# A change to a kernel

A Trainium2 kernel in Tile. Each change is traced through the code before it is run; then its result is given, and at the end why.

## The inputs

From the reference program:

~~~python
D_MODEL = 1024
BATCH = 1
SEQ = 2048
DEPTH = 1
GRID_W = 64
CTX_LEN = 256
N_MIXERS = 3
EPS = 1e-6
D_FF = -(-8 * D_MODEL // (3 * 256)) * 256
D_RNN = (4 * D_MODEL // 3) // 256 * 256
LRU_BLOCK_W = 128
LRU_BLOCKS = D_RNN // LRU_BLOCK_W
LRU_C = 8.0
CONV_W = 4
CONV_LEFT = 2
NA_HEAD_DIM = 64
NA_HEADS = D_MODEL // NA_HEAD_DIM
WIN_ROWS = 8
WIN_COLS = 16
HG_DK = 128
HG_HEADS = D_MODEL // HG_DK
HG_DV = D_MODEL // HG_HEADS
HG_CHUNK = 64
kernel_name = 'hybrid_rglru_natten_hgrn2_prefix_trunk'
_drawn_inputs = setup_inputs
def setup_inputs(seed: int = 0) -> dict:
    key = jax.random.key(seed)
    ks = iter(jax.random.split(key, 32))
    def nrm(shape, scale):
        return scale * jax.random.normal(next(ks), shape, jnp.float32)
    n_a, n_b, n_c = [len(range(kind, DEPTH, N_MIXERS)) for kind in range(N_MIXERS)]
    u = jax.random.uniform(next(ks), (n_a, 2, D_RNN), jnp.float32, 0.9, 0.999)
    s = u ** (1.0 / LRU_C)
    inp = {}
    inp['x'] = nrm((BATCH, SEQ, D_MODEL), 1.0)
    inp['c'] = nrm((BATCH, D_MODEL), 1.0)
    inp['ctx'] = nrm((BATCH, CTX_LEN, D_MODEL), 1.0)
    inp['c_ctx'] = nrm((D_MODEL,), 1.0)
    inp['mod_w'] = nrm((DEPTH, D_MODEL, 6 * D_MODEL), D_MODEL ** -0.5)
    inp['mod_b'] = nrm((DEPTH, 6 * D_MODEL), 0.02)
    inp['norm_mix_g'] = 1.0 + nrm((DEPTH, D_MODEL), 0.02)
    inp['norm_ffn_g'] = 1.0 + nrm((DEPTH, D_MODEL), 0.02)
    inp['ffn_w_gu'] = nrm((DEPTH, D_MODEL, 2 * D_FF), D_MODEL ** -0.5)
    inp['ffn_w_down'] = nrm((DEPTH, D_FF, D_MODEL), D_FF ** -0.5)
    inp['lru_w_in'] = nrm((n_a, D_MODEL, 2 * D_RNN), D_MODEL ** -0.5)
    inp['lru_conv_w'] = nrm((n_a, CONV_W, D_RNN), CONV_W ** -0.5)
    inp['lru_conv_b'] = nrm((n_a, D_RNN), 0.02)
    inp['lru_gate_w'] = nrm((n_a, 2, 2, LRU_BLOCKS, LRU_BLOCK_W, LRU_BLOCK_W), LRU_BLOCK_W ** -0.5)
    inp['lru_gate_b'] = nrm((n_a, 2, 2, D_RNN), 0.02)
    inp['lru_lambda'] = jnp.log(s) - jnp.log1p(-s)
    inp['lru_w_out'] = nrm((n_a, D_RNN, D_MODEL), D_RNN ** -0.5)
    inp['na_w_qkv'] = nrm((n_b, D_MODEL, 3 * D_MODEL), D_MODEL ** -0.5)
    inp['na_q_norm_g'] = 1.0 + nrm((n_b, NA_HEAD_DIM), 0.02)
    inp['na_k_norm_g'] = 1.0 + nrm((n_b, NA_HEAD_DIM), 0.02)
    inp['na_rpb'] = nrm((n_b, NA_HEADS, 2 * WIN_ROWS - 1, 2 * WIN_COLS - 1), 0.05)
    inp['na_w_o'] = nrm((n_b, D_MODEL, D_MODEL), D_MODEL ** -0.5)
    inp['hg_w_in'] = nrm((n_c, D_MODEL, 5 * D_MODEL), D_MODEL ** -0.5)
    inp['hg_lb_logits'] = nrm((DEPTH, D_MODEL), 0.1)
    inp['hg_norm_g'] = 1.0 + nrm((n_c, HG_DV), 0.02)
    inp['hg_w_o'] = nrm((n_c, D_MODEL, D_MODEL), D_MODEL ** -0.5)
    return inp
def setup_inputs(seed=0):
    import zlib
    import numpy as np
    out = dict(_drawn_inputs(seed))
    spreads = {}
    factors = {'ctx': 3.35, 'norm_mix_g': 3.055, 'norm_ffn_g': 8.0, 'lru_gate_b': 8.0}
    for name, (base, spread) in spreads.items():
        noise = np.random.default_rng([zlib.crc32(name.encode()), seed]).standard_normal(out[name].shape)
        drawn = base * np.exp(spread * noise) if base else spread * noise
        out[name] = __import__('jax').numpy.asarray(drawn.astype(out[name].dtype))
    for name, factor in factors.items():
        out[name] = (out[name] * factor).astype(out[name].dtype)
    return out
~~~

## The kernel

This version passes the check below. Parts that the changes do not touch are left out, as marked.

~~~python
import concourse.bass as bass
import concourse.tile as tile
from concourse import mybir
from concourse.masks import make_identity
F32 = mybir.dt.float32
F32R = mybir.dt.float32r
I32 = mybir.dt.int32
AF = mybir.ActivationFunctionType
ALU = mybir.AluOpType
PSUM = bass.MemoryType.PSUM
P = 128
D = 1024
KD = D // P
R = 1280
NB = R // P
FF = 2816
NF = FF // P
T = 2048
C = 512
NC_ = T // C
TC = 256
EPS = 1e-6
LRU_C = 8.0
LD = 10
KIND = dict(r="rec", g="gate", z="z")
ORDER = (
# ... lines 27 to 31 left out
class ByTag:
    def __init__(self, pools, groups):
        self.pool = {t: p for p, g in zip(pools, groups) for t in g}
    def tile(self, shape, dtype, *, tag, **kw):
        return self.pool[tag].tile(shape, dtype, tag=tag, **kw)
class Trunk:
    def __init__(self, tc, io):
        self.tc, self.nc, self.io = tc, tc.nc, io
        self.last_table = self.turn = self.after = None
    def table(self, ins):
        if self.last_table is not None:
            self.behind(ins, self.last_table)
        self.last_table = ins.ins.name
        return ins
    def in_turn(self, ins):
        if self.turn is not None:
            if self.turn:
                self.behind(ins, self.turn)
            self.turn = ins.ins.name
        return ins
    def behind(self, ins, name):
        self.tc.add_manual_dep(
            ins.ins, name, mybir.DependencyInfo(mybir.DependencyClass.NoSync, mybir.DependencyReason.DATA),
            reason="order within a queue")
    def act(self, out, in_, func, bias=0.0, scale=1.0):
        return self.table(self.nc.scalar.activation(out, in_, func, bias=bias, scale=scale))
    def split_w(self, raw, name, eng_h=None, eng_l=None):
        nc = self.nc
        n = raw.shape[-1]
        pool, b = (self.wp, 3) if n == 1024 else (self.te, 2)
        h = pool.tile([P, n], F32R, tag=f"wh{n}", name=f"wh_{name}", bufs=b)
        l = pool.tile([P, n], F32R, tag=f"wl{n}", name=f"wl_{name}", bufs=b)
        if eng_h == "v":
            nc.vector.tensor_copy(h, raw)
        else:
            self.in_turn(nc.scalar.copy(h, raw))
        (eng_l or nc.vector).tensor_tensor(out=l, in0=raw, in1=h.bitcast(F32), op=ALU.subtract)
        return h, l
    def unit(self, src, name, **kw):
        n = src.shape[-1]
        pool, b = (self.wp, 3) if n == 1024 else (self.te, 1)
        with self.tc.high_priority(offset=self.w_off):
            raw = pool.tile([P, n], F32, tag=f"raw{n}", name=f"raw_{name}", bufs=b)
            dma = self.nc.sync.dma_start(raw, src)
            self.last_raw = dma.ins.name
            if self.after:
                self.behind(dma, self.after)
            return self.split_w(raw, name, **kw)
    def mm3(self, ps, w, x, first, last, shared=False):
        mm = self.nc.tensor.matmul
        ins = mm(ps, w[0], x[0], start=first, stop=False, skip_group_check=shared)
        mm(ps, w[0], x[1], start=False, stop=False, skip_group_check=shared)
        mm(ps, w[1], x[0], start=False, stop=last, skip_group_check=shared)
        return ins
    def bank(self, name, n=C):
        t = self.pp.tile([P, C], F32, tag="ps", name=name, bufs=7)
        return t[:, :n]
    def rstd_of(self, ss, name):
        nc = self.nc
        n = ss.shape[-1]
        sm = lambda s, dt=F32: self.sp.tile([P, n], dt, tag=f"rs_{s}{n}", name=f"{name}_{s}", bufs=2)
# ... lines 93 to 97 left out
        for _ in range(3):
# ... lines 99 to 103 left out
    def spread(self, y, name):
        nc = self.nc
        n = y.shape[-1]
        diag = self.sp.tile([P, n, P], F32, tag="diag", name=f"{name}_diag", bufs=1)
        nc.vector.tensor_tensor(
            out=diag, in0=self.ident.unsqueeze(1).broadcast_to((P, n, P)),
            in1=y.unsqueeze(2).broadcast_to((P, n, P)), op=ALU.mult)
        ps = self.bank(f"{name}_bc", n * P)
        nc.tensor.matmul(ps, self.ones, diag.rearrange("p n t -> p (n t)"), start=True, stop=True)
        return ps
    def bc_sbuf(self, ps, name):
        n = ps.shape[-1]
        bc = self.sp.tile([P, C], F32, tag="bc", name=f"bc{name}", bufs=2)[:, :n]
        self.nc.scalar.copy(bc, ps)
        return bc
    def constants(self, first):
        nc, cp, io = self.nc, self.cp, self.io
        self.ident = cp.tile([P, P], F32, name="ident")
        make_identity(nc, self.ident)
        self.ones = cp.tile([P, P], F32, name="ones")
        nc.vector.memset(self.ones, 1.0)
        def load(key, shape):
            t = cp.tile(list(shape), F32, name=f"c_{key}")
            nc.sync.dma_start(t, io[key])
            return t
# ... lines 129 to 133 left out
        self.sc = cp.tile([P, KD, 2], F32, name="silu_c")
        self.act(self.sc, cc, AF.Silu)
        self.mb1 = cp.tile([P, 48], F32, name="mod_b1")
        nc.vector.tensor_scalar_add(self.mb1, self.mod_b, 1.0)
    def constants_rest(self):
        nc, cp, io = self.nc, self.cp, self.io
        def load(key, shape):
            t = cp.tile(list(shape), F32, name=f"c_{key}")
            nc.sync.dma_start(t, io[key])
            return t
        self.conv_w = load("conv_w", (P, NB, 4))
        self.conv_b = load("conv_b", (P, NB))
# ... lines 146 to 148 left out
        self.state = cp.tile([P, 2, NB], F32, name="state")
        self.halo = cp.tile([P, NB, 4], F32, name="halo")
        self.edge = cp.tile([P, NB, 3, 2], F32, name="edge")
    def decay(self):
        nc, cp, lam = self.nc, self.cp, self.lam
        v = nc.vector
        t = lambda s: cp.tile([P, 2 * NB], F32, name=f"sp_{s}")
# ... lines 156 to 171 left out
        self.c_a = cp.tile([P, 2, NB], F32, name="c_a")
        self.c_t = cp.tile([P, 2, NB], F32, name="c_t")
        v.tensor_scalar_mul(self.c_a.rearrange("p d n -> p (d n)"), p, -LRU_C)
        v.tensor_scalar_mul(self.c_t.rearrange("p d n -> p (d n)"), p, 0.5 * LRU_C)
    def mod_first(self):
        nc = self.nc
        self.A = self.cp.tile([P, KD, 2], F32, name="A_mix")
        self.B = self.cp.tile([P, KD, 2], F32, name="B_mix")
        z = self.wp.tile([P, KD, P], F32, tag="raw1024", name="mod_z", bufs=3)
        nc.gpsimd.memset(z, 0.0)
        st = self.te.tile([P, KD, P], F32R, tag="xtok", name="mod_st", bufs=1)
        nc.vector.tensor_copy(z[:, :, 0:2], self.sc)
        nc.vector.tensor_copy(st, z)
        nc.vector.tensor_tensor(out=st[:, :, 2:4], in0=self.sc, in1=st[:, :, 0:2].bitcast(F32), op=ALU.subtract)
        sel = self.cp.tile([P, 2], F32, name="sel")
        nc.vector.tensor_tensor(out=sel, in0=self.ident[:, 0:2], in1=self.ident[:, 2:4], op=ALU.add)
        self.mod_st, self.sel = st, sel
        self.sc_row = self.te.tile([P, D], F32, tag="row", name="silu_row", bufs=1)
# ... lines 190 to 192 left out
    def mod_quarter(self, q):
        nc, st, sel = self.nc, self.mod_st, self.sel
        ps = self.bank(f"ps_mod{q}")
        for k in range(KD):
            raw = self.tp.tile([P, C], F32, tag="i", name=f"raw_modf{q}_{k}", bufs=self.ni)
            self.last_mod = nc.sync.dma_start(raw, self.io["mod_f"][q, k]).ins.name
            tags, bufs = (("a", "a"), self.na) if k % 3 == 0 else (("uh", "ul"), self.nu)
            h, l = (self.te.tile([P, C], F32R, tag=tag, name=f"w{s}_modf{q}_{k}", bufs=bufs)
                    for s, tag in zip("hl", tags))
            nc.scalar.copy(h, raw)
            (nc.gpsimd if k % 3 == 0 else nc.vector).tensor_tensor(out=l, in0=raw, in1=h.bitcast(F32), op=ALU.subtract)
            for w in (h, l):
                nc.tensor.matmul(ps, st[:, k, :], w, start=(k == 0 and w is h), stop=(k == KD - 1 and w is l))
        rows = self.tp.tile([P, C], F32, tag="g", name=f"mod_rows{q}", bufs=2)
        nc.scalar.copy(rows, ps)
        pc = self.pp.tile([P, C], F32, tag="st", name=f"ps_modc{q}", bufs=1)[:, :8].rearrange("p (i s) -> p i s", s=2)
        for i in range(4):
            mm = nc.tensor.matmul(pc[:, i, :], rows[:, i * P : (i + 1) * P], sel,
                                  start=(i == 0), stop=(i == 3), skip_group_check=True)
        self.mod_done = mm.ins.name
        kb, part = (q // 2) * 4, q % 2
        ks = slice(kb, kb + 4)
        wide = lambda t: t.unsqueeze(2).broadcast_to((P, 4, 2))
        if part == 0:
            nc.vector.tensor_tensor(out=self.B[:, ks, :], in0=pc, in1=wide(self.mod_b[:, ks]), op=ALU.add)
        else:
            nc.vector.tensor_tensor(out=self.A[:, ks, :], in0=pc, in1=wide(self.mb1[:, KD + kb : KD + kb + 4]),
                                    op=ALU.add)
            ins = nc.vector.tensor_tensor(out=self.A[:, ks, :], in0=self.A[:, ks, :], in1=wide(self.g_mix[:, ks]),
                                          op=ALU.mult)
            self.scale_done = ins.ins.name
    def mod_rest(self, m):
        nc = self.nc
        if m == 2 * KD:
            self.modv = self.cp.tile([P, 32], F32, name="modv")
        raw = self.wp.tile([P, D], F32, tag="raw1024", name=f"raw_mod{m}", bufs=3)
# ... lines 229 to 235 left out
        if m == 5 * KD - 1:
            self.A2 = self.cp.tile([P, KD], F32, name="A_ffn")
            nc.vector.scalar_tensor_tensor(out=self.A2, in0=self.modv[:, 16:24], scalar=1.0,
                                           in1=self.g_ffn, op0=ALU.add, op1=ALU.mult)
    def norm1_load(self, seg, j):
        t0 = seg * C + j * P
        xt = self.te.tile([P, D], F32, tag="xtok", name=f"xtok{seg}_{j}", bufs=1)
        self.behind(self.nc.sync.dma_start(xt, self.io["x"][t0 : t0 + P]), self.last_raw)
        return xt
    def norm1_stats(self, seg, j, xt):
        nc = self.nc
        n = C // P
        if j == 0:
            self.ss = self.sp.tile([P, n], F32, tag=f"ss{n}", name=f"ss{seg}", bufs=2)
        self.behind(nc.scalar.activation(xt, xt, AF.Square, accum_out=self.ss[:, j : j + 1]), self.last_X)
        return self.rstd_of(self.ss, f"rstd{seg}") if j == n - 1 else None
    def first_loads(self, seg):
# ... lines 253 to 257 left out
        for k in range(0, KD, w):
            if seg < 0:
                t = self.te.tile([P, w, n], F32, tag="u", name=f"xc{k}", bufs=self.nu)
            else:
                t = self.tp.tile([P, w, n], F32, tag="r", name=f"x0_{k}", bufs=self.nr)
# ... lines 263 to 265 left out
    def first_stats(self, xs):
        nc = self.nc
        n0 = TC // P
        ps = self.bank("ss_first", n0 + C // P)
        for s, n, c0 in ((-1, TC, 0), (0, C, n0)):
            acc = self.tp.tile([P, C + 8], F32, tag="X", name=f"acc{s}", bufs=2)[:, :n]
            for k in range(KD):
                sq = acc
                if k:
                    sq = self.tp.tile([P, C], F32, tag="g", name=f"sq{s}_{k}", bufs=2)[:, :n]
# ... lines 276 to 282 left out
        return {-1: y[:, :n0], 0: y[:, n0:]}
    def first_scale(self, xs, bc, after=None):
        for x in xs:
            ins = self.nc.vector.tensor_tensor(out=x, in0=x, in1=bc, op=ALU.mult)
            if after:
                self.behind(ins, after)
    def norm1_apply(self, seg, bc, xs=None, ks=range(KD)):
# ... lines 290 to 293 left out
        for k in ks:
            if xs is None:
                xr = self.te.tile([P, C], F32, tag="xr", name=f"xr{seg}_{k}", bufs=3)
                dma = nc.sync.dma_start(xr, self.io["x_t"][seg][:, k, :])
                if self.after:
                    self.behind(dma, self.after)
            else:
                xr = xs[k]
            a, b = self.A[:, k, s : s + 1], self.B[:, k, s : s + 1]
            if xs is None:
                nc.vector.scalar_tensor_tensor(out=xr, in0=xr, scalar=a, in1=bc, op0=ALU.mult, op1=ALU.mult)
            else:
                nc.vector.tensor_scalar(out=xr, in0=xr, scalar1=a, scalar2=b, op0=ALU.mult, op1=ALU.add)
            if seg < 0:
                hl = self.hp.tile([P, 2, TC], F32R, tag="hx0", name=f"hc{k}", bufs=KD)
                h, l = hl[:, 0, :], hl[:, 1, :]
            else:
                ring = ("hx1", "hx0", "hx1", "hx1")[seg] if k < KD // 2 else ("hx1", "hx1", "hx0", "hx1")[seg]
                bufs = KD if ring == "hx0" else 2 * KD
                h = self.hp.tile([P, C], F32R, tag=ring, name=f"hh{seg}_{k}", bufs=bufs)
                l = self.hp.tile([P, C], F32R, tag=ring, name=f"hl{seg}_{k}", bufs=bufs)
            if xs is None:
                nc.scalar.activation(h, xr, AF.Identity, bias=b, scale=1.0)
                nc.vector.scalar_tensor_tensor(
                    out=l, in0=xr, scalar=b, in1=h.bitcast(F32), op0=ALU.add, op1=ALU.subtract)
            else:
                nc.scalar.copy(h, xr)
                (nc.gpsimd if seg < 0 else nc.vector).tensor_tensor(out=l, in0=xr, in1=h.bitcast(F32), op=ALU.subtract)
            out.append((h, l))
        return out
    def slot(self, tag, seg, n, w, dt=F32):
        if seg >= 0:
            return self.te.tile([P, C + 2], dt, tag=tag, name=f"{tag}{seg}_{n}", bufs=self.nu)[:, :w]
        if n % 2 == 0:
            self.packed[tag] = self.te.tile([P, 2, TC], dt, tag=tag, name=f"{tag}c_{n}", bufs=self.nu)
        return self.packed[tag][:, n % 2]
    def gate_slot(self, tag, seg, n, d, w):
        bufs = dict(r=self.nr, i=self.ni, a=self.na)[tag]
        if seg >= 0:
            return self.tp.tile([P, C + 2], F32, tag=tag, name=f"{tag}{seg}_{n}_{d}", bufs=bufs)[:, :w]
        if d == 0:
            self.packed[tag] = self.tp.tile([P, 2, TC], F32, tag=tag, name=f"{tag}c_{n}", bufs=bufs)
        return self.packed[tag][:, d]
    def u_tiles(self, seg, n, w):
        return (self.slot("u", seg, n, w), self.slot("uh", seg, n, w, F32R), self.slot("ul", seg, n, w, F32R))
    def rec_unit(self, seg, n, w, hx):
        nc = self.nc
        L = TC if seg < 0 else C
        ps = self.bank(f"ps_rec{seg}_{n}", L)
        for k in range(KD):
            ws = slice(k * P, (k + 1) * P)
            mm = self.mm3(ps, (w[0][:, ws], w[1][:, ws]), hx[k], k == 0, k == KD - 1)
            if k == 0 and (seg, n) == (0, 1):
                self.behind(mm, self.mod_done)
        with self.tc.high_priority(offset=150):
            return self.conv(seg, n, ps, L)
    def conv(self, seg, n, ps, L):
        nc = self.nc
        X = self.tp.tile([P, C + 8], F32, tag="X", name=f"X{seg}_{n}", bufs=2)
        if seg <= 0:
            nc.gpsimd.memset(X[:, 0:4], 0.0)
        else:
            nc.gpsimd.tensor_copy(X[:, 0:4], self.halo[:, n, :])
        if seg < 0 or seg == NC_ - 1:
            nc.gpsimd.memset(X[:, 4 + L : 6 + L], 0.0)
        self.last_X = nc.scalar.copy(X[:, 4 : 4 + L], ps).ins.name
        if 0 <= seg < NC_ - 1:
            nc.gpsimd.tensor_copy(self.halo[:, n, :], X[:, C : C + 4])
        j0 = 2 if seg <= 0 else 0
        j1 = TC + 2 if seg < 0 else (C + 2 if seg == NC_ - 1 else C)
        w_ = j1 - j0
        u, uh, ul = self.u_tiles(seg, n, w_)
        nc.vector.tensor_scalar(out=u, in0=X[:, j0:j1], scalar1=self.conv_w[:, n, 0:1],
                                scalar2=self.conv_b[:, n : n + 1], op0=ALU.mult, op1=ALU.add)
        for i in range(1, 4):
            nc.vector.scalar_tensor_tensor(out=u, in0=X[:, j0 + i : j1 + i], scalar=self.conv_w[:, n, i : i + 1],
                                           in1=u, op0=ALU.mult, op1=ALU.add)
        nc.vector.tensor_copy(uh, u)
        nc.vector.tensor_tensor(out=ul, in0=u, in1=uh.bitcast(F32), op=ALU.subtract)
        start = 0 if seg <= 0 else seg * C - 2
        return dict(seg=seg, n=n, u=u, uh=uh, ul=ul, w=w_, start=start)
    def gate_unit(self, seg, n, w, hx, direct=False):
        nc = self.nc
        ps = self.bank(f"ps_gate{seg}_{n}")
        for k in range(KD):
            ws = slice(k * P, (k + 1) * P)
            mm = self.mm3(ps, (w[0][:, ws], w[1][:, ws]), hx[k], k == 0, k == KD - 1)
            if k == 0 and (seg, n) == (0, 0):
                self.behind(mm, self.mod_done)
        if direct:
            g = self.tp.tile([P, C], F32, tag="i", name=f"g{seg}_{n}", bufs=self.ni)
            self.act(g, ps, AF.Gelu_apprx_tanh)
            return g
        g = self.tp.tile([P, C], F32, tag="g", name=f"g{seg}_{n}", bufs=2)
        nc.scalar.copy(g, ps)
        nc.sync.dma_start(self.d_g[n][:, seg * C : (seg + 1) * C], g)
    def z_unit(self, U, gw):
        nc = self.nc
        seg, w, n = U["seg"], U["w"], U["n"]
        U["dirs"] = (0,) if 0 <= seg < NC_ - 1 else (0, 1)
        H = TC + 2
        U["r"], U["i"] = [], []
        for d in range(2):
            r = self.gate_slot("r", seg, n, d, w)
            i = self.gate_slot("i", seg, n, d, w)
            U["r"].append(r)
            U["i"].append(i)
            both = self.bank(f"ps_z{seg}_{n}_{d}t") if w > C or seg < 0 else None
            parts = []
            for q, dst in ((1, i), (0, r)):
                ws = slice((2 * d + q) * P, (2 * d + q + 1) * P)
                wg = (gw[0][:, ws], gw[1][:, ws])
                for a, b in [(0, w)] if w <= C else [(0, H), (H, w)]:
                    if b - a == TC:
                        ps = both[:, (1 - q) * TC : (2 - q) * TC]
                        self.mm3(ps, wg, (U["uh"][:, a:b], U["ul"][:, a:b]), q == 1, q == 0, shared=True)
                    else:
                        ps = self.bank(f"ps_z{seg}_{n}_{d}{q}", b - a)
                        self.mm3(ps, wg, (U["uh"][:, a:b], U["ul"][:, a:b]), True, True)
                    parts.append((dst[:, a:b], ps, q))
            for dst, ps, q in parts:
                self.act(dst, ps, AF.Sigmoid, bias=self.gate_b[:, d, q, n : n + 1])
            nc.gpsimd.tensor_tensor(out=i, in0=i, in1=U["u"], op=ALU.mult)
            s0 = U["start"]
            if d not in U["dirs"]:
                nc.sync.dma_start(self.d_ab[n][:, 0, s0 : s0 + w], r)
                nc.sync.dma_start(self.d_ab[n][:, 1, s0 : s0 + w], i)
            elif d == 1 and seg == NC_ - 1:
                nc.gpsimd.tensor_copy(self.edge[:, n, 0, :], r[:, 0:2])
                nc.gpsimd.tensor_copy(self.edge[:, n, 1, :], i[:, 0:2])
    def a_tables(self, units):
        for U in units:
            n = U["n"]
            U["a"] = []
            for d in U["dirs"]:
                a, r = self.gate_slot("a", U["seg"], n, d, U["w"]), U["r"][d]
                U["a"].append(a)
                self.act(a, r, AF.Exp, scale=self.c_a[:, d, n : n + 1])
                self.act(r, r, AF.Tanh, scale=self.c_t[:, d, n : n + 1])
        for U in units:
            for d in U["dirs"]:
                self.act(U["r"][d], U["r"][d], AF.Sqrt)
    def a_unit(self, U):
        nc = self.nc
        seg, n, w, s0 = U["seg"], U["n"], U["w"], U["start"]
        for d in U["dirs"]:
            a, r, i = U["a"][d], U["r"][d], U["i"][d]
            nc.vector.scalar_tensor_tensor(out=r, in0=a, scalar=1.0, in1=r, op0=ALU.add, op1=ALU.mult)
            nc.vector.tensor_tensor(out=r, in0=r, in1=i, op=ALU.mult)
            step = 1 - 2 * d
            nc.vector.tensor_tensor_scan(out=i[:, ::step], data0=a[:, ::step], data1=r[:, ::step],
                                         initial=0.0 if seg < 0 else self.state[:, d, n : n + 1],
                                         op0=ALU.mult, op1=ALU.add)
        h, hb = U["i"]
        if seg < NC_ - 1:
            nc.gpsimd.tensor_copy(self.state[:, 0, n : n + 1], h[:, w - 1 : w])
        if seg < 0:
            nc.gpsimd.tensor_copy(self.state[:, 1, n : n + 1], hb[:, 0:1])
        elif seg == NC_ - 1:
            nc.gpsimd.tensor_copy(self.edge[:, n, 2, :], h[:, 0:2])
            nc.gpsimd.tensor_copy(self.state[:, 1, n : n + 1], hb[:, 2:3])
            nc.vector.tensor_tensor(out=hb[:, 2:], in0=hb[:, 2:], in1=h[:, 2:], op=ALU.add)
            if n < NB - 4:
                nc.sync.dma_start(self.d_rec[n], hb[:, 2:])
            else:
                self.rec[n] = hb[:, 2:]
        else:
            nc.sync.dma_start(self.d_hf[n][:, s0 : s0 + w], h)
    def sweep1(self):
        nc, io = self.nc, self.io
        self.nu, self.nr, self.ni, self.na = 5, 9, 9, 6
        self.d_g = [self.dp.tile([P, T], F32, name=f"d_g{n}") for n in range(NB)]
        self.d_hf = [self.dp.tile([P, T], F32, name=f"d_hf{n}") for n in range(NB)]
        self.d_ab = [self.dp.tile([P, 2, T], F32, name=f"d_ab{n}") for n in range(NB)]
        self.d_rec = [self.dp.tile([P, C], F32, name=f"d_rec{n}") for n in range(NB)]
        self.d_rg = [[self.dp.tile([P, C], F32, name=f"d_rg{c}_{n}") for n in range(NB)] for c in range(NC_)]
        self.d_x1 = [self.dp.tile([P, KD, C], F32, name=f"d_x1{c}") for c in range(NC_)]
        self.packed, self.rec = {}, {}
        xs = {}
        self.constants(lambda: xs.update({-1: self.first_loads(-1)}))
# ... lines 474 to 485 left out
        ends = {}
        for p in range(NC_):
            sizes = [5, 5] if 0 < p < NC_ - 1 else [3, 3, 2, 2]
            ends[p] = [sum(sizes[: i + 1]) - 1 for i in range(len(sizes))]
            jobs += [(KIND[j[0]], p, int(j[1])) for j in ORDER[p].split()]
        work = [j for j in jobs if j[0] != "z"]
        W, ahead = {}, 0
        def fetch(upto):
            nonlocal ahead
            while ahead < len(work) and ahead <= upto:
                k, p, n = work[ahead]
                W[work[ahead]] = self.unit(io["w_rec" if k == "rec" else "w_gate"][n], f"{k}{p}_{n}",
                                           eng_h="v", eng_l=nc.gpsimd)
                ahead += 1
        self.w_off = 0
        self.after = self.last_mod
        fetch(1)
        self.after = None
        self.mod_quarter(2)
        self.mod_quarter(3)
        hx = {s: self.norm1_apply(s, None, xs[s], low) for s in (-1, 0)}
        for k in high:
            for s in (-1, 0):
                hx[s] += self.norm1_apply(s, None, xs[s], (k,))
        self.after = self.last_mod
        self.constants_rest()
        rest = list(range(2 * KD, 6 * KD))
        spans = (range(1, 9), range(0, 9), range(0, 9), range(0, 6))
        pend = []
        y = None
        for job in jobs:
            kind, p, n = job
# ... lines 518 to 520 left out
            if kind == "rec":
                w = W.pop(job)
                for s in ([-1, 0] if p == 0 else [p]):
                    pend.append(self.rec_unit(s, n, w, hx[s]))
                if p < NC_ - 1 and 2 <= n < 6:
                    y = self.norm1_stats(p + 1, n - 2, xt)
                if p < NC_ - 1 and 1 <= n < 5:
                    xt = self.norm1_load(p + 1, n - 1)
                if p < NC_ - 1 and n == 8 + (p == 0):
                    b = self.bc_sbuf(self.spread(y, f"n1_{p + 1}"), f"n1_{p + 1}")
                    hx[p + 1] = self.norm1_apply(p + 1, b)
                if (p, n) == (0, 2):
                    self.decay()
                if (p, n) == (1, 0):
                    self.after = None
                if n in spans[p]:
                    self.mod_rest(rest.pop(0))
            elif kind == "gate":
                direct = p == NC_ - 1 and n >= NB - 4
                g = self.gate_unit(p, n, W.pop(job), hx[p], direct)
                if direct:
                    self.rg_last(n, g)
                if p == NC_ - 1 and n == 6:
                    self.gelus(range(5))
            else:
                gw = self.unit(io["gate_w"][n], f"gw{p}_{n}", eng_h="v", eng_l=nc.gpsimd)
                units = [U for U in pend if (max(U["seg"], 0), U["n"]) == (p, n)]
                for U in units:
                    self.z_unit(U, gw)
                if n in ends[p]:
                    units = [U for U in pend if (max(U["seg"], 0), U["n"]) <= (p, n)]
                    pend = [U for U in pend if (max(U["seg"], 0), U["n"]) > (p, n)]
                    self.a_tables(units)
                    for U in units:
                        self.a_unit(U)
                if p == NC_ - 1 and n == NB - 1:
                    self.gelus(range(5, NB - 4))
    def gelus(self, ns):
        for n in ns:
            if n < 5:
                tag = ("u", "u", "u", "uh", "ul")[n]
                g = self.te.tile([P, C + 2], F32, tag=tag, name=f"g3_{n}", bufs=self.nu)[:, :C]
            else:
                g = self.te.tile([P, C], F32, tag="xr", name=f"g3_{n}", bufs=3)
            self.nc.sync.dma_start(g, self.d_g[n][:, (NC_ - 1) * C :])
            self.act(g, g, AF.Gelu_apprx_tanh)
            self.rg_last(n, g)
    def temp(self, tags, key, name, two=False):
        tag, bufs = tags[key]
        return self.tp.tile([P, 2, C] if two else [P, C], F32, tag=tag, name=name, bufs=bufs)
    def back_load(self, c, n, tags):
# ... lines 572 to 575 left out
        for k in ("bg", "ba"):
            t[k] = self.hp.tile([P, C], F32, tag="h2", name=f"{k}{c}_{n}", bufs=20)
# ... lines 578 to 584 left out
    def back_tables(self, units, step):
        act = lambda *a, **k: self.in_turn(self.act(*a, **k))
        for n, t in units:
            if step == 0:
                act(t["bg"], t["bg"], AF.Gelu_apprx_tanh)
            elif step == 1:
                act(t["ba"], t["br"], AF.Exp, scale=self.c_a[:, 1, n : n + 1])
                act(t["br"], t["br"], AF.Tanh, scale=self.c_t[:, 1, n : n + 1])
            else:
                act(t["br"], t["br"], AF.Sqrt)
    def back(self, c, units):
        nc = self.nc
        for n, t in units:
# ... lines 598 to 603 left out
            if c > 0:
                nc.vector.tensor_copy(st, i[:, 0:1])
            nc.vector.tensor_tensor(out=hf, in0=hf, in1=i, op=ALU.add)
            nc.vector.tensor_tensor(out=hf, in0=hf, in1=g, op=ALU.mult)
            nc.sync.dma_start(self.d_rg[c][n], hf)
    def rg_last(self, n, g):
        nc = self.nc
        t = self.rec.get(n)
        if t is None:
            t = self.te.tile([P, C], F32, tag="xr", name=f"rec_{n}", bufs=3)
            nc.sync.dma_start(t, self.d_rec[n])
        nc.vector.tensor_tensor(out=g, in0=t, in1=g, op=ALU.mult)
        nc.sync.dma_start(self.d_rg[NC_ - 1][n], g)
    def rg_parts(self, c, tags):
        nc = self.nc
        rg = []
        if c == NC_ - 1:
            pool, tag, bufs = self.aa, "act", 20
        else:
            pool, tag, bufs = self.hp, "h2", 20
        part = lambda n, s: pool.tile([P, C], F32R, tag=tag, name=f"rg{s}{c}_{n}", bufs=bufs)
        for n in range(NB):
            raw = self.temp(tags, "rgr", f"rgr{c}_{n}")
            nc.sync.dma_start(raw, self.d_rg[c][n])
            h, l = part(n, "h"), part(n, "l")
            if c == NC_ - 1 and n < 4:
                nc.gpsimd.tensor_copy(h, raw)
                nc.gpsimd.tensor_tensor(out=l, in0=raw, in1=h.bitcast(F32), op=ALU.subtract)
            else:
                nc.scalar.copy(h, raw)
                nc.vector.tensor_tensor(out=l, in0=raw, in1=h.bitcast(F32), op=ALU.subtract)
            rg.append((h, l))
        return rg
    def x1_of(self, c, d, ps, ts, acc, tags):
        nc = self.nc
        n = ts.stop - ts.start
        x1 = self.temp(tags, "x1", f"x1_{c}_{d}_{ts.start}")[:, :n]
        nc.sync.dma_start(x1, self.io["x_t"][c][:, d, ts])
        nc.vector.scalar_tensor_tensor(out=x1, in0=ps, scalar=self.modv[:, d : d + 1], in1=x1,
                                       op0=ALU.mult, op1=ALU.add)
        nc.sync.dma_start(self.d_x1[c][:, d, ts], x1)
        self.square_sum(c, d, x1, acc, tags)
    def square_sum(self, c, d, x1, acc, tags):
        nc = self.nc
        n = x1.shape[-1]
        if d == 0:
            nc.scalar.activation(acc, x1, AF.Square)
        else:
            sq = self.temp(tags, "sq", f"sq{c}_{d}")[:, :n]
            nc.scalar.activation(sq, x1, AF.Square)
            nc.vector.tensor_tensor(out=acc, in0=acc, in1=sq, op=ALU.add)
    def rstd_cols(self, acc, name):
        nc = self.nc
        n = acc.shape[-1] // P
        ps = self.pp.tile([P, C], F32, tag="st", name=f"ss_ps{name}", bufs=1)[:, :n]
        for j in range(n):
            nc.tensor.matmul(ps[:, j : j + 1], acc[:, j * P : (j + 1) * P], self.ones[:, :1],
                             start=(j == 0), stop=(j == n - 1), skip_group_check=True)
        return self.rstd_of(ps, f"rstd2_{name}")
    def bc_of(self, y, name):
        return self.bc_sbuf(self.spread(y, f"n2_{name}"), name)
    def w_out(self, c, rg, tags):
        acc = self.temp(tags, "acc", f"acc{c}")
        for dg in range(2):
            ps = [self.bank(f"ps_wo{c}_{dg}{i}") for i in range(4)]
            for np_ in range(NB // 2):
                w = self.unit(self.io["w_out"][dg, np_], f"wo{c}_{dg}{np_}")
                for i in range(4):
                    for j in range(2):
                        n = 2 * np_ + j
                        ws = slice(j * C + i * P, j * C + (i + 1) * P)
                        self.mm3(ps[i], (w[0][:, ws], w[1][:, ws]), rg[n], n == 0, n == NB - 1)
            for i in range(4):
                self.x1_of(c, 4 * dg + i, ps[i], slice(0, C), acc, tags)
        return acc
    def w_out_halves(self, c, rg, tags, beside):
        nc = self.nc
        H = C // 2
        both = self.temp(tags, "acc", f"acc{c}")
        for t in range(2):
            ts = slice(t * H, (t + 1) * H)
            acc = both[:, ts]
            ps = [self.bank(f"ps_wo{c}_{t}{i}") for i in range(4)]
            for np_ in range(NB // 2):
                ws2 = [self.unit(self.io["w_out"][dg, np_], f"wo{c}_{t}{dg}{np_}",
                                 eng_h="v" if t == np_ == 0 else None,
                                 eng_l=nc.gpsimd if dg == 0 and (t or np_) else nc.vector)
                       for dg in range(2)]
                for d in range(KD):
                    for j in range(2):
                        n = 2 * np_ + j
                        w = ws2[d // 4]
                        ws = slice(j * C + (d % 4) * P, j * C + (d % 4 + 1) * P)
                        self.mm3(ps[d // 2][:, (d % 2) * H : (d % 2 + 1) * H], (w[0][:, ws], w[1][:, ws]),
                                 (rg[n][0][:, ts], rg[n][1][:, ts]), n == 0 and d % 2 == 0,
                                 n == NB - 1 and d % 2 == 1, shared=True)
                beside(t, np_)
            hi = self.tc.high_priority(offset=400)
            hi.__enter__()
            for i in range(KD // 2):
                two = self.temp(tags, "x1" if i < 3 else "ld", f"x1_{c}_{i}_{t}")[:, :].rearrange("p (d t) -> p d t", d=2)
                self.behind(nc.sync.dma_start(two, self.io["x_t"][c][:, 2 * i : 2 * i + 2, ts]), self.last_raw)
                for e in range(2):
                    d, x1 = 2 * i + e, two[:, e, :]
                    nc.vector.scalar_tensor_tensor(out=x1, in0=ps[i][:, e * H : (e + 1) * H],
                                                   scalar=self.modv[:, d : d + 1], in1=x1,
                                                   op0=ALU.mult, op1=ALU.add)
                    self.square_sum(c, d, x1, acc, tags)
                nc.sync.dma_start(self.d_x1[c][:, 2 * i : 2 * i + 2, ts], two)
            hi.__exit__(None, None, None)
            yield acc
    def norm2(self, c, k, h, l, ts, bc, tag="x1", bufs=None):
        nc = self.nc
        n = ts.stop - ts.start
        x1 = self.tp.tile([P, C], F32, tag=tag, name=f"x1n_{c}_{k}_{ts.start}", bufs=bufs or self.nx)[:, :n]
        nc.sync.dma_start(x1, self.d_x1[c][:, k, ts])
        nc.vector.scalar_tensor_tensor(out=x1, in0=x1, scalar=self.A2[:, k : k + 1], in1=bc,
                                       op0=ALU.mult, op1=ALU.mult)
        b = self.modv[:, 8 + k : 9 + k]
        nc.scalar.activation(h[:, ts], x1, AF.Identity, bias=b, scale=1.0)
        nc.vector.scalar_tensor_tensor(out=l[:, ts], in0=x1, scalar=b, in1=h[:, ts].bitcast(F32),
                                       op0=ALU.add, op1=ALU.subtract)
    def h2_tiles(self, c, k):
        return tuple(self.hp.tile([P, C], F32R, tag="h2", name=f"h2{s}{c}_{k}", bufs=20) for s in "hl")
    def up_mm(self, c, f, ab, ps, h2, t=None):
        w = self.unit(self.io["gu"][f, ab], f"gu{c}_{f}_{ab}_{t}",
                      eng_l=self.nc.gpsimd if t is not None and (ab or f or t) else None)
        ts = slice(0, C) if t is None else slice(t * C // 2, (t + 1) * C // 2)
        for k in range(KD):
            ws = slice(k * P, (k + 1) * P)
            self.mm3(ps[:, ts], (w[0][:, ws], w[1][:, ws]), (h2[k][0][:, ts], h2[k][1][:, ts]),
                     k == 0 and t != 1, k == KD - 1 and t != 0, shared=t is not None)
    def up_act(self, c, f, ps):
        nc = self.nc
        s = self.tp.tile([P, C], F32, tag="silu", name=f"silu{c}_{f}", bufs=2)
        self.act(s, ps[0], AF.Silu)
        nc.vector.tensor_tensor(out=s, in0=ps[1], in1=s, op=ALU.mult)
        pool, bufs = (self.aa, 20) if f < 10 else (self.ab, 24)
        h = pool.tile([P, C], F32R, tag="act", name=f"ah{c}_{f}", bufs=bufs)
        l = pool.tile([P, C], F32R, tag="act", name=f"al{c}_{f}", bufs=bufs)
        nc.scalar.copy(h, s)
        nc.vector.tensor_tensor(out=l, in0=s, in1=h.bitcast(F32), op=ALU.subtract)
        return h, l
    def ffn_up(self, c, h2, after, second_half=None):
        out, split = [], 0
        if second_half:
            split = 3
            ps = [[self.bank(f"ps_gu{c}_{f}_{ab}") for ab in range(2)] for f in range(split)]
            for t in range(2):
                for f in range(split):
# ... lines 754 to 765 left out
    def ffn_down(self, c, a, after=None):
        nc, io = self.nc, self.io
        for dg in range(2):
# ... lines 769 to 778 left out
            for i in range(4):
                d = 4 * dg + i
                tag, bufs = ("x1", self.nx) if c else ("ld", LD)
                x1 = self.tp.tile([P, C], F32, tag=tag, name=f"x1o_{c}_{d}", bufs=bufs)
# ... lines 783 to 786 left out
    def sweep2(self):
# ... lines 788 to 793 left out
        H = C // 2
        half = []
        def beside_out(t, np_):
            if t == 1 and np_ == 1:
                half.append(self.bc_of(self.rstd_cols(half[0], f"{top}_0"), f"{top}_0"))
            if t == 1 and np_ >= 2:
                for k in range(3 * (np_ - 2), min(3 * (np_ - 1), KD)):
                    self.norm2(top, k, *h2[k], slice(0, H), half[1], "ld", LD)
# ... lines 802 to 804 left out
        def second_half(f):
            if f == 1:
                with self.tc.high_priority(offset=400):
                    half.append(self.rstd_cols(acc1, f"{top}_1"))
            elif f == 2:
                with self.tc.high_priority(offset=400):
                    bc1 = self.spread(half[-1], f"n2_{top}_1")
                    for k in range(KD):
                        self.norm2(top, k, *h2[k], slice(H, C), bc1, "ld", LD)
        for c in range(top, -1, -1):
            def beside_up(f, c=c):
                if c == top:
                    for m, f0 in enumerate((3, 7, 10, 14, 17)):
                        ns = (2 * m, 2 * m + 1)
                        if f == f0:
                            for n in ns:
                                loads[n] = self.back_load(c - 1, n, T2)
                        if f == f0 + 2:
                            units = [(n, loads.pop(n)) for n in ns]
                            for step in range(3):
                                self.back_tables(units, step)
                            self.back(c - 1, units)
            a = self.ffn_up(c, h2, beside_up, second_half if c == top else None)
            if c > 0:
                acc = self.w_out(c - 1, self.rg_parts(c - 1, T2), T2)
                h2, bc = [], []
            def beside_down(dg, fp, c=c):
                if c > 1:
                    s = dg * (NF // 2) + fp
# ... lines 834 to 852 left out
    def run(self):
        tc = self.tc
        with (
            tc.tile_pool(name="cp", bufs=1) as self.cp,
            tc.tile_pool(name="sp", bufs=2) as self.sp,
            tc.tile_pool(name="dp", bufs=1, space=bass.MemoryType.DRAM) as self.dp,
            tc.tile_pool(name="pp", bufs=1, space=PSUM) as self.pp,
            tc.tile_pool(name="wp", bufs=3) as self.wp,
        ):
            with (
                tc.tile_pool(name="s1a", bufs=1) as pa,
                tc.tile_pool(name="s1b", bufs=1) as pb,
                tc.tile_pool(name="s1c", bufs=1) as pc,
                tc.tile_pool(name="s1d", bufs=1) as pd,
# ... lines 867 to 871 left out
            with (
                tc.tile_pool(name="actb", bufs=1, reuse_waits="tile") as self.ab,
                tc.tile_pool(name="h2", bufs=1, reuse_waits="tile") as self.hp,
                tc.tile_pool(name="t2", bufs=1, reuse_waits="tile") as self.tp,
                tc.tile_pool(name="acta", bufs=1, reuse_waits="tile") as self.aa,
# ... lines 877 to 879 left out
def kernel(**inputs):
# ... lines 881 to 889 left out
    gu = v["ffn_w_gu"][0]
    def wrow(a):
        m = a.shape[0] // P
        return a.reshape(m // 2, 2, P, 2, C).transpose(3, 0, 2, 1, 4).reshape(2, m // 2, P, 2 * C)
# ... lines 894 to 916 left out
    io = {k: nc.dram_tensor(f"in_{k}", a.shape, F32, kind="ExternalInput").ap() for k, a in arrays.items()}
    io["out"] = nc.dram_tensor("out_t", (NC_, P, KD, C), F32, kind="ExternalOutput").ap()
# ... lines 919 to 924 left out
~~~

## The check

Each version is built for the chip and then run in the instruction-level simulator with its race detector on. The run must end, and the outputs must be finite and agree with the reference within bounds. A version can fail by a data race, a semaphore race, a deadlock, NaN or inf, wrong values, a read of memory that it has not written, or a refusal by the build. The simulator fills memory that was never written with NaN and refuses most reads of bytes that still belong to an earlier tile. Tile gives a tile its slot at its first write; tiles of one tag take their slots in the order in which the code first writes them, while other ready work may be reordered; a deadlock over slots is found when the kernel is built. The race detector takes semaphore waits and drains, with what follows from them, as order. Queue order serves between TensorE's matmuls and transposes, except in the row-tile case below; on another engine it does not order a compute instruction's write after an earlier compute instruction's read, whatever the distance. It also counts as data races, when nothing orders them, two engines on one PSUM bank and 32-partition quadrant, reads included; two matmuls from different row tiles of one tiling mode into one bank and quadrant; and two Pool instructions in which different Q7 cores both read or both write the same 16 partitions, the cores being counted from each operand's start partition. A wait on an engine's compute instruction covers its earlier compute instructions. Most reads of SBUF or PSUM bytes last written under another tensor's name are refused, padding included.

## Change 1, to the kernel above

~~~diff
--- before.py
+++ after.py
@@ -200,7 +200,7 @@
             h, l = (self.te.tile([P, C], F32R, tag=tag, name=f"w{s}_modf{q}_{k}", bufs=bufs)
                     for s, tag in zip("hl", tags))
             nc.scalar.copy(h, raw)
-            (nc.gpsimd if k % 3 == 0 else nc.vector).tensor_tensor(out=l, in0=raw, in1=h.bitcast(F32), op=ALU.subtract)
+            nc.vector.tensor_tensor(out=l, in0=raw, in1=h.bitcast(F32), op=ALU.subtract)
             for w in (h, l):
                 nc.tensor.matmul(ps, st[:, k, :], w, start=(k == 0 and w is h), stop=(k == KD - 1 and w is l))
         rows = self.tp.tile([P, C], F32, tag="g", name=f"mod_rows{q}", bufs=2)
@@ -318,14 +318,14 @@
                     out=l, in0=xr, scalar=b, in1=h.bitcast(F32), op0=ALU.add, op1=ALU.subtract)
             else:
                 nc.scalar.copy(h, xr)
-                (nc.gpsimd if seg < 0 else nc.vector).tensor_tensor(out=l, in0=xr, in1=h.bitcast(F32), op=ALU.subtract)
+                nc.vector.tensor_tensor(out=l, in0=xr, in1=h.bitcast(F32), op=ALU.subtract)
             out.append((h, l))
         return out
-    def slot(self, tag, seg, n, w, dt=F32):
+    def slot(self, tag, seg, n, dt=F32):
         if seg >= 0:
-            return self.te.tile([P, C + 2], dt, tag=tag, name=f"{tag}{seg}_{n}", bufs=self.nu)[:, :w]
+            return self.te.tile([P, C + 8], dt, tag=tag, name=f"{tag}{seg}_{n}", bufs=self.nu)
         if n % 2 == 0:
-            self.packed[tag] = self.te.tile([P, 2, TC], dt, tag=tag, name=f"{tag}c_{n}", bufs=self.nu)
+            self.packed[tag] = self.te.tile([P, 2, TC + 4], dt, tag=tag, name=f"{tag}c_{n}", bufs=self.nu)
         return self.packed[tag][:, n % 2]
     def gate_slot(self, tag, seg, n, d, w):
         bufs = dict(r=self.nr, i=self.ni, a=self.na)[tag]
@@ -334,8 +334,8 @@
         if d == 0:
             self.packed[tag] = self.tp.tile([P, 2, TC], F32, tag=tag, name=f"{tag}c_{n}", bufs=bufs)
         return self.packed[tag][:, d]
-    def u_tiles(self, seg, n, w):
-        return (self.slot("u", seg, n, w), self.slot("uh", seg, n, w, F32R), self.slot("ul", seg, n, w, F32R))
+    def u_tiles(self, seg, n):
+        return (self.slot("u", seg, n), self.slot("uh", seg, n, F32R), self.slot("ul", seg, n, F32R))
     def rec_unit(self, seg, n, w, hx):
         nc = self.nc
         L = TC if seg < 0 else C
@@ -349,27 +349,25 @@
             return self.conv(seg, n, ps, L)
     def conv(self, seg, n, ps, L):
         nc = self.nc
-        X = self.tp.tile([P, C + 8], F32, tag="X", name=f"X{seg}_{n}", bufs=2)
+        u, uh, ul = self.u_tiles(seg, n)
+        cw, cb = self.conv_w[:, n], self.conv_b[:, n : n + 1]
+        v = nc.vector
         if seg <= 0:
-            nc.gpsimd.memset(X[:, 0:4], 0.0)
+            v.tensor_scalar(out=u[:, 2:4], in0=self.ones[:, 0:2], scalar1=cb, scalar2=None, op0=ALU.mult)
         else:
-            nc.gpsimd.tensor_copy(X[:, 0:4], self.halo[:, n, :])
-        if seg < 0 or seg == NC_ - 1:
-            nc.gpsimd.memset(X[:, 4 + L : 6 + L], 0.0)
-        self.last_X = nc.scalar.copy(X[:, 4 : 4 + L], ps).ins.name
+            v.tensor_copy(u[:, 0:4], self.halo[:, n, :])
+        self.last_X = nc.scalar.activation(u[:, 4 : 4 + L], ps, AF.Identity, bias=cb, scale=cw[:, 0:1]).ins.name
+        for i in range(1, 4):
+            part = u[:, 4 - i : 4 - i + L]
+            v.scalar_tensor_tensor(out=part, in0=ps, scalar=cw[:, i : i + 1], in1=part, op0=ALU.mult, op1=ALU.add)
         if 0 <= seg < NC_ - 1:
-            nc.gpsimd.tensor_copy(self.halo[:, n, :], X[:, C : C + 4])
+            v.tensor_copy(self.halo[:, n, :], u[:, C : C + 4])
         j0 = 2 if seg <= 0 else 0
         j1 = TC + 2 if seg < 0 else (C + 2 if seg == NC_ - 1 else C)
         w_ = j1 - j0
-        u, uh, ul = self.u_tiles(seg, n, w_)
-        nc.vector.tensor_scalar(out=u, in0=X[:, j0:j1], scalar1=self.conv_w[:, n, 0:1],
-                                scalar2=self.conv_b[:, n : n + 1], op0=ALU.mult, op1=ALU.add)
-        for i in range(1, 4):
-            nc.vector.scalar_tensor_tensor(out=u, in0=X[:, j0 + i : j1 + i], scalar=self.conv_w[:, n, i : i + 1],
-                                           in1=u, op0=ALU.mult, op1=ALU.add)
-        nc.vector.tensor_copy(uh, u)
-        nc.vector.tensor_tensor(out=ul, in0=u, in1=uh.bitcast(F32), op=ALU.subtract)
+        u, uh, ul = u[:, j0:j1], uh[:, :w_], ul[:, :w_]
+        nc.scalar.copy(uh, u)
+        v.tensor_tensor(out=ul, in0=u, in1=uh.bitcast(F32), op=ALU.subtract)
         start = 0 if seg <= 0 else seg * C - 2
         return dict(seg=seg, n=n, u=u, uh=uh, ul=ul, w=w_, start=start)
     def gate_unit(self, seg, n, w, hx, direct=False):
@@ -413,14 +411,14 @@
                     parts.append((dst[:, a:b], ps, q))
             for dst, ps, q in parts:
                 self.act(dst, ps, AF.Sigmoid, bias=self.gate_b[:, d, q, n : n + 1])
-            nc.gpsimd.tensor_tensor(out=i, in0=i, in1=U["u"], op=ALU.mult)
+            nc.vector.tensor_tensor(out=i, in0=i, in1=U["u"], op=ALU.mult)
             s0 = U["start"]
             if d not in U["dirs"]:
                 nc.sync.dma_start(self.d_ab[n][:, 0, s0 : s0 + w], r)
                 nc.sync.dma_start(self.d_ab[n][:, 1, s0 : s0 + w], i)
             elif d == 1 and seg == NC_ - 1:
-                nc.gpsimd.tensor_copy(self.edge[:, n, 0, :], r[:, 0:2])
-                nc.gpsimd.tensor_copy(self.edge[:, n, 1, :], i[:, 0:2])
+                nc.vector.tensor_copy(self.edge[:, n, 0, :], r[:, 0:2])
+                nc.vector.tensor_copy(self.edge[:, n, 1, :], i[:, 0:2])
     def a_tables(self, units):
         for U in units:
             n = U["n"]
@@ -446,12 +444,12 @@
                                          op0=ALU.mult, op1=ALU.add)
         h, hb = U["i"]
         if seg < NC_ - 1:
-            nc.gpsimd.tensor_copy(self.state[:, 0, n : n + 1], h[:, w - 1 : w])
+            nc.vector.tensor_copy(self.state[:, 0, n : n + 1], h[:, w - 1 : w])
         if seg < 0:
-            nc.gpsimd.tensor_copy(self.state[:, 1, n : n + 1], hb[:, 0:1])
+            nc.vector.tensor_copy(self.state[:, 1, n : n + 1], hb[:, 0:1])
         elif seg == NC_ - 1:
-            nc.gpsimd.tensor_copy(self.edge[:, n, 2, :], h[:, 0:2])
-            nc.gpsimd.tensor_copy(self.state[:, 1, n : n + 1], hb[:, 2:3])
+            nc.vector.tensor_copy(self.edge[:, n, 2, :], h[:, 0:2])
+            nc.vector.tensor_copy(self.state[:, 1, n : n + 1], hb[:, 2:3])
             nc.vector.tensor_tensor(out=hb[:, 2:], in0=hb[:, 2:], in1=h[:, 2:], op=ALU.add)
             if n < NB - 4:
                 nc.sync.dma_start(self.d_rec[n], hb[:, 2:])
@@ -495,7 +493,7 @@
             while ahead < len(work) and ahead <= upto:
                 k, p, n = work[ahead]
                 W[work[ahead]] = self.unit(io["w_rec" if k == "rec" else "w_gate"][n], f"{k}{p}_{n}",
-                                           eng_h="v", eng_l=nc.gpsimd)
+                                           eng_h=None)
                 ahead += 1
         self.w_off = 0
         self.after = self.last_mod
@@ -543,7 +541,7 @@
                 if p == NC_ - 1 and n == 6:
                     self.gelus(range(5))
             else:
-                gw = self.unit(io["gate_w"][n], f"gw{p}_{n}", eng_h="v", eng_l=nc.gpsimd)
+                gw = self.unit(io["gate_w"][n], f"gw{p}_{n}", eng_h=None)
                 units = [U for U in pend if (max(U["seg"], 0), U["n"]) == (p, n)]
                 for U in units:
                     self.z_unit(U, gw)
@@ -626,12 +624,8 @@
             raw = self.temp(tags, "rgr", f"rgr{c}_{n}")
             nc.sync.dma_start(raw, self.d_rg[c][n])
             h, l = part(n, "h"), part(n, "l")
-            if c == NC_ - 1 and n < 4:
-                nc.gpsimd.tensor_copy(h, raw)
-                nc.gpsimd.tensor_tensor(out=l, in0=raw, in1=h.bitcast(F32), op=ALU.subtract)
-            else:
-                nc.scalar.copy(h, raw)
-                nc.vector.tensor_tensor(out=l, in0=raw, in1=h.bitcast(F32), op=ALU.subtract)
+            nc.scalar.copy(h, raw)
+            nc.vector.tensor_tensor(out=l, in0=raw, in1=h.bitcast(F32), op=ALU.subtract)
             rg.append((h, l))
         return rg
     def x1_of(self, c, d, ps, ts, acc, tags):
@@ -686,8 +680,7 @@
             ps = [self.bank(f"ps_wo{c}_{t}{i}") for i in range(4)]
             for np_ in range(NB // 2):
                 ws2 = [self.unit(self.io["w_out"][dg, np_], f"wo{c}_{t}{dg}{np_}",
-                                 eng_h="v" if t == np_ == 0 else None,
-                                 eng_l=nc.gpsimd if dg == 0 and (t or np_) else nc.vector)
+                                 eng_h="v" if t == np_ == 0 else None)
                        for dg in range(2)]
                 for d in range(KD):
                     for j in range(2):
@@ -726,8 +719,7 @@
     def h2_tiles(self, c, k):
         return tuple(self.hp.tile([P, C], F32R, tag="h2", name=f"h2{s}{c}_{k}", bufs=20) for s in "hl")
     def up_mm(self, c, f, ab, ps, h2, t=None):
-        w = self.unit(self.io["gu"][f, ab], f"gu{c}_{f}_{ab}_{t}",
-                      eng_l=self.nc.gpsimd if t is not None and (ab or f or t) else None)
+        w = self.unit(self.io["gu"][f, ab], f"gu{c}_{f}_{ab}_{t}",)
         ts = slice(0, C) if t is None else slice(t * C // 2, (t + 1) * C // 2)
         for k in range(KD):
             ws = slice(k * P, (k + 1) * P)
~~~

### Trace

**Step 1. The diff, hunk by hunk.**
- `mod_quarter`: the `l` subtract for k = 0, 3, 6 moves from Pool to VectorE; tags `a`, `uh`, `ul` are unchanged.
- `norm1_apply`: the seg −1 `l` subtract moves to VectorE.
- `slot`: tiles of `u`, `uh`, `ul` become `[P, C + 8]`, and the packed ones `[P, 2, TC + 4]`; the width argument goes.
- `u_tiles`: loses `w`.
- `conv`: the `X` tile goes. The convolution accumulates in `u` from PSUM, `halo` holds partial sums, and `uh` is made on ScalarE.
- `z_unit`, `a_unit`: the product and the small copies into `edge` and `state` move to VectorE.
- `fetch`, gate weights: `h` moves to ScalarE and `l` to VectorE.
- `rg_parts`, `w_out_halves`, `up_mm`: Pool branches move to ScalarE or VectorE.

**Step 2. Engine moves in `mod_quarter` and `norm1_apply`.** The operands are SBUF tiles starting at partition 0, so both inputs start in one quadrant. The producer of `h` is `nc.scalar.copy(h, raw)` or `nc.scalar.copy(h, xr)`, and Tile adds a wait for the tracked dependency. These close.

**Step 3. Slot sizes.** An ordinary tile is 520 × 4 = 2080 bytes, and a packed one is 2 × 260 × 4 = 2080 bytes. The old ordinary tile was 514 × 4 = 2056. Growth is at most 24 bytes on each of 3 × 5 slots, 360 bytes in all. The total cannot be formed from the printed lines, and the growth is small. `gelus` asks for `[P, C + 2]` under these tags, which fits a slot sized to the largest.

**Step 4. Index ranges in `conv`.** The ScalarE write is `u[:, 4 : 4 + L]`. For seg −1, L = 256, so it writes columns 4..259 of 260. For other segments it writes 4..515 of 520. The parts begin at 4 − i: i = 1 covers 3..L+2, i = 2 covers 2..L+1, and i = 3 covers 1..L. Nothing leaves its tile or crosses into the other packed half.

**Step 5. Does the arithmetic match the old sum?** Formerly u[m] = b + Σ w_i X[m+i], with X[4+t] = x[t]. The new term i adds w_i x[t] at m = t + 4 − i, which is the same term.

At a middle segment, seg = 1, the previous `u[:, C : C + 4]` arrives through `halo`. Column 0 has all four terms, column 1 lacks w3, column 2 lacks w2 and w3, and column 3 lacks w1 to w3. The current parts starting at 1, 2 and 3 supply exactly these, and columns 0..3 all exist before they are read.

At seg = 3, j1 = 514. Column 513 gets w0 x[509], w1 x[510] and w2 x[511]; the missing w3 term was the zero pad. The sums agree.

**Step 6. The start of a sequence, seg −1 and seg 0.** Here the only initialisation on the left is

`v.tensor_scalar(out=u[:, 2:4], in0=self.ones[:, 0:2], scalar1=cb, ...)`

which sets columns 2 and 3 to the bias. The ScalarE write begins at column 4. Before the loop, columns 0 and 1 have no writer.

Does a later instruction read them? The loop runs `range(1, 4)` for every segment:
- i = 1: part 3..L+2, all written.
- i = 2: part 2..L+1, all written.
- i = 3: `part = u[:, 1 : 1 + L]`, with `in1=part`.

The third trip reads column 1. For seg 0 that is bytes 4..7 of the tile in each partition. For packed seg −1 it is column 1 of the half; with odd n, it is column 261 of the flat pair. The even-n half writes only flat columns 1..259, so it does not supply 261. No earlier line of this `conv` writes column 1 for seg ≤ 0.

**Step 7. Is the later slice a closure?** `u[:, j0:j1]` with j0 = 2 drops column 1, so its value never reaches `uh`, `z_unit` or an output. The instruction nevertheless reads it as an operand before writing it. The check fails such a read of memory that was not written, whether or not the result is used, so the slice does not close the question.

**Step 8. What do those bytes hold?** Tag `u` has five slots (`self.nu` = 5), and `first_loads` also takes `u` tiles (`xc{k}`) for the context; its loop step is in a left-out line. A new `u` tile falls either on a fresh slot, whose column 1 holds the NaN fill, or on a slot whose bytes belong to an `xc` tile or an earlier `u` tile, a read of which is refused.

Seg −1 and seg 0 together make five packed pairs and ten ordinary tiles in five slots, so reuse is certain even without the `xc` tiles. The fault arises at the first `rec` job of p = 0, because the loop calls `rec_unit` for s = −1 and then s = 0.

**Step 9. PSUM and operand legality in `conv`.** Each VectorE `scalar_tensor_tensor` takes one PSUM tensor, `ps`; `part` is in SBUF and `cw`, `cb` are pointer scalars. The Trainium skill's PSUM page allows at most one PSUM tensor input and does not count pointer scalars, so the form is legal. ScalarE and VectorE both read the bank, but both also touch overlapping columns of `u`, and Tile serialises same-bank access within a tensor. `self.conv_w[:, n]` is `[P, 4]`, and the scale and bias are `[P, 1]` slices.

**Step 10. Remaining hunks.** `halo` is copied after the parts, and columns C..C+3 lie inside 4..515. `uh[:, :w_]` is fully written by the ScalarE copy and `ul` by the subtract. `edge` and `state` sources have writers, and Tile orders their readers. With `eng_h=None`, `split_w` calls `self.in_turn`; `self.turn` starts as None, so the printed lines add no dependency there in the first sweep. `rg_parts` uses the former else branch for every n. In `up_mm` and `w_out_halves`, `eng_l` defaults to VectorE with the same operands. Lines of `sweep1` and `sweep2` are left out and not judged.

**Step 11. Weighing.** The convolution algebra, bounds and engine rules hold. The fault is the i = 3 accumulate reading `u[:, 1]` at seg −1 and seg 0, where initialisation starts at column 2. It depends on no schedule and comes with the first recurrent unit. On a fresh slot and on a reused one alike, it is a read of bytes that this tile never wrote. The forecast is a failure by such a read.

Verdict before the run: it reads memory that it has not written, or goes out of bounds (chance of passing: 4 in 100).

### Result

The version read memory that it had not written, or went out of bounds.

~~~text
RuntimeError: Attempt to read data for sbuf tensor uc_0_749 (id: 198) accessed memory that's partially uninitialized
~~~

## Trying a fix

Step 6 found this fault. The message's `uc_0_749` is the packed `u` tile of segment −1 at n = 0, whose i = 3 part reads column 1 before any write. The bias must start at column 1, for segment 0 too; 749 and id 198 are only labels.

~~~diff
--- before.py
+++ after.py
@@ -354,5 +354,5 @@
         v = nc.vector
         if seg <= 0:
-            v.tensor_scalar(out=u[:, 2:4], in0=self.ones[:, 0:2], scalar1=cb, scalar2=None, op0=ALU.mult)
+            v.tensor_scalar(out=u[:, 1:4], in0=self.ones[:, 0:3], scalar1=cb, scalar2=None, op0=ALU.mult)
         else:
             v.tensor_copy(u[:, 0:4], self.halo[:, n, :])
~~~

Columns 1 to 3 now hold the bias before the parts read them, for both packed halves and for segment 0. Column 0 stays unwritten there, but no part and no later slice reads it. Column 1 is dropped by j0 = 2, so no result changes. Tile sizes and instruction counts stay the same. The remaining risk is a later fault that the early stop hid, such as a race or a wrong value in a later segment. Chance of passing: 91 in 100.

The patched version passed the check.

The run confirms that the bias in column 1 is enough; it names no instruction and was not made on a chip. The patch removes the read that the check refused: the i = 3 part now reads only written columns for `seg <= 0`. By the code it changes no output, because column 1 is dropped, so beyond meeting the rule on unwritten bytes it only quiets the check. It adds no instruction and gives up no part of the change. Starting that part at column 2 for `seg <= 0`, with `ps` read from its column 1, looks like another place to mend, untried. The engine moves passed only together, so no hunk is proven alone.

## Why change 1 failed

The deciding rule comes from the check: bytes must be written before a VectorE instruction reads them, even if the result is discarded.

In the kernel before the change, `memset(X[:, 0:4], 0.0)` filled the left margin, and the first `tensor_scalar` wrote all of `u` before the in-place accumulation.

By the code a chip would not be harmed (not run): the operation is elementwise, `u[:, j0:j1]` drops the column, and `halo` takes only `u[:, C : C + 4]`.

The trace in hindsight. Step 6 decided it, by listing the columns read on each trip; step 7 rightly refused to let the later slice close it. Recounted: 5 packed pairs and 10 ordinary tiles, 2080 bytes each, at most 24 × 15 = 360 bytes of growth, and the terms of columns 0..3 and 513 all hold. Step 8 left open whether a fresh or a reused slot would be met; the message settles that the bytes counted as uninitialized, in the first packed context tile. Its remark on `xc` tiles leaned on the partly left-out `first_loads`, and it said so. The arithmetic and operand forms of steps 5 and 9 stand unchanged in the patched version, which passed.

To carry over. When a convolution is rewritten to accumulate shifted parts in place, compare the lowest column that any shift reads with the first column initialised at the sequence start, even if a later slice drops that column.
